# Final output path: per-tile transposes, quarter evacuation and quarter stores, with unused scalar-engine step code removed

A Trainium2 kernel in raw Bass, reviewed for correctness before it was run.

## The reference

~~~python
import math
import jax, jax.numpy as jnp
from jax import lax
import numpy as np
D_MODEL = 1024
BATCH = 1
SEQ = 256
DEPTH = 2
CONF_WIDTH = 512
CONF_KERNEL = 31
SSM_D_INNER = 1024
SSM_HEADDIM = 64
SSM_HEADS = SSM_D_INNER // SSM_HEADDIM
SSM_GROUPS = 2
SSM_STATE = 128
SSM_CONV = 4
SSM_CHUNK = 128
SSM_XBC = SSM_D_INNER + 2 * SSM_GROUPS * SSM_STATE
ATTN_HEADS = 8
ATTN_HEAD_DIM = 64
ATTN_WIDTH = ATTN_HEADS * ATTN_HEAD_DIM
MOBA_BLOCK = 256
MOBA_TOPK = 3
MOBA_Q_CHUNK = 64
FFN_DENSE = 2816
N_EXPERTS = 8
MOE_TOPK = 2
FFN_EXPERT = 3584
N_BRANCHES = 3
EPS = 1e-6
IN_SPLITS = (2 * CONF_WIDTH, SSM_D_INNER, SSM_XBC, SSM_HEADS, 3 * ATTN_WIDTH, N_BRANCHES * D_MODEL)
IN_WIDTH = 2 * CONF_WIDTH + SSM_D_INNER + SSM_XBC + SSM_HEADS + 3 * ATTN_WIDTH + N_BRANCHES * D_MODEL
kernel_name = 'hybrid_conformer_ssd_moba_moe_block'
def _split(a, sizes):
    idx = np.cumsum(np.array(sizes))[:-1].tolist()
    return jnp.split(a, idx, axis=-1)
def _rmsnorm(x, w):
    xf = x.astype(jnp.float32)
    y = xf * lax.rsqrt(jnp.mean(xf * xf, axis=-1, keepdims=True) + EPS)
    return (y * w.astype(jnp.float32)).astype(x.dtype)
def _layernorm(x, w, b):
    xf = x.astype(jnp.float32)
    mu = jnp.mean(xf, axis=-1, keepdims=True)
    xc = xf - mu
    y = xc * lax.rsqrt(jnp.mean(xc * xc, axis=-1, keepdims=True) + EPS)
    return (y * w.astype(jnp.float32) + b.astype(jnp.float32)).astype(x.dtype)
def _causal_dwconv(x, w, b):
    k = w.shape[0]
    y = lax.conv_general_dilated(
        x, w[:, None, :].astype(x.dtype), window_strides=(1,), padding=((k - 1, 0),),
        dimension_numbers=('NWC', 'WIO', 'NWC'), feature_group_count=x.shape[-1])
    return y + b
def _swiglu(h, wg, wu, wd):
    return (jax.nn.silu(h @ wg) * (h @ wu)) @ wd
def _ssd(x, dt, a, bm, cm, d_skip):
    bsz, s, h, p = x.shape
    g, n = bm.shape[2], bm.shape[3]
    r = h // g
    lc = SSM_CHUNK
    nc = s // lc
    xr = x.reshape(bsz, nc, lc, g, r, p)
    dtr = dt.reshape(bsz, nc, lc, g, r)
    br = bm.reshape(bsz, nc, lc, g, n)
    cr = cm.reshape(bsz, nc, lc, g, n)
    ad = (dtr * a.reshape(g, r)).astype(jnp.float32).transpose(0, 3, 4, 1, 2)
    a_cum = jnp.cumsum(ad, axis=-1)
    xdt = xr * dtr[..., None]
    causal = jnp.tril(jnp.ones((lc, lc), dtype=bool))
    seg = a_cum[..., :, None] - a_cum[..., None, :]
    lmat = jnp.where(causal, jnp.exp(jnp.where(causal, seg, 0.0)), 0.0)
    cb = jnp.einsum('bclgn,bcsgn->bgcls', cr, br)
    y_diag = jnp.einsum('bgrcls,bcsgrp->bclgrp', cb[:, :, None] * lmat, xdt)
    decay_states = jnp.exp(a_cum[..., -1:] - a_cum)
    states = jnp.einsum('bcsgn,bgrcs,bcsgrp->bcgrpn', br, decay_states, xdt)
    chunk_decay = jnp.exp(a_cum[..., -1])
    def step(hstate, inp):
        s_c, d_c = inp
        return hstate * d_c[..., None, None] + s_c, hstate
    h0 = jnp.zeros((bsz, g, r, p, n), dtype=states.dtype)
    _, prev = lax.scan(step, h0, (jnp.moveaxis(states, 1, 0), jnp.moveaxis(chunk_decay, -1, 0)))
    y_off = jnp.einsum('bclgn,cbgrpn,bgrcl->bclgrp', cr, prev, jnp.exp(a_cum))
    y = y_diag + y_off + xr * d_skip.reshape(g, r)[:, :, None]
    return y.reshape(bsz, s, h * p)
def _gated_group_rmsnorm(y, z, w):
    gz = (y * jax.nn.silu(z)).astype(jnp.float32)
    shp = gz.shape
    gg = gz.reshape(shp[:-1] + (SSM_GROUPS, shp[-1] // SSM_GROUPS))
    gg = gg * lax.rsqrt(jnp.mean(gg * gg, axis=-1, keepdims=True) + EPS)
    return (gg.reshape(shp) * w.astype(jnp.float32)).astype(y.dtype)
def _moba(q, k, v):
    bsz, s, h, dh = q.shape
    nb = -(-s // MOBA_BLOCK)
    pad = nb * MOBA_BLOCK - s
    k_eff = min(MOBA_TOPK, nb)
    scale = ATTN_HEAD_DIM ** -0.5
    qt = q.transpose(0, 2, 1, 3)
    kt = jnp.pad(k.transpose(0, 2, 1, 3), ((0, 0), (0, 0), (0, pad), (0, 0)))
    vt = jnp.pad(v.transpose(0, 2, 1, 3), ((0, 0), (0, 0), (0, pad), (0, 0)))
    kb = kt.reshape(bsz, h, nb, MOBA_BLOCK, dh)
    vb = vt.reshape(bsz, h, nb, MOBA_BLOCK, dh)
    kmean = jnp.mean(kb.astype(jnp.float32), axis=3)
    bi = jnp.arange(bsz)[:, None, None, None]
    hi = jnp.arange(h)[None, :, None, None]
    def chunk(i):
        q0 = i * MOBA_Q_CHUNK
        blk = q0 // MOBA_BLOCK
        qc = lax.dynamic_slice_in_dim(qt, q0, MOBA_Q_CHUNK, axis=2)
        qpos = q0 + jnp.arange(MOBA_Q_CHUNK)
        gate = jnp.einsum('bhqd,bhnd->bhqn', qc.astype(jnp.float32), kmean)
        gate = jnp.where(jnp.arange(nb) < blk, gate, -jnp.inf)
        _, top_i = lax.top_k(gate, k_eff)
        valid = jnp.arange(k_eff) < blk
        kg = kb[bi, hi, top_i]
        vg = vb[bi, hi, top_i]
        s_sel = jnp.einsum('bhqd,bhqjkd->bhqjk', qc, kg).astype(jnp.float32) * scale
        s_sel = jnp.where(valid[:, None], s_sel, -jnp.inf)
        s_sel = s_sel.reshape(bsz, h, MOBA_Q_CHUNK, k_eff * MOBA_BLOCK)
        k_own = lax.dynamic_slice_in_dim(kt, blk * MOBA_BLOCK, MOBA_BLOCK, axis=2)
        v_own = lax.dynamic_slice_in_dim(vt, blk * MOBA_BLOCK, MOBA_BLOCK, axis=2)
        kpos = blk * MOBA_BLOCK + jnp.arange(MOBA_BLOCK)
        s_own = jnp.einsum('bhqd,bhkd->bhqk', qc, k_own).astype(jnp.float32) * scale
        s_own = jnp.where(kpos[None, :] <= qpos[:, None], s_own, -jnp.inf)
        prob = jax.nn.softmax(jnp.concatenate([s_sel, s_own], axis=-1), axis=-1).astype(v.dtype)
        p_sel = prob[..., :k_eff * MOBA_BLOCK].reshape(bsz, h, MOBA_Q_CHUNK, k_eff, MOBA_BLOCK)
        p_own = prob[..., k_eff * MOBA_BLOCK:]
        return (jnp.einsum('bhqjk,bhqjkd->bhqd', p_sel, vg)
                + jnp.einsum('bhqk,bhkd->bhqd', p_own, v_own))
    out = lax.map(chunk, jnp.arange(s // MOBA_Q_CHUNK))
    return out.transpose(1, 0, 3, 2, 4).reshape(bsz, s, h * dh)
def _token_mixer(h, w_in, conf_conv_w, conf_conv_b, conf_ln_w, conf_ln_b, conf_out,
                 ssm_conv_w, ssm_conv_b, ssm_dt_bias, ssm_A_log, ssm_D, ssm_norm_w, ssm_out,
                 attn_out, mix_out):
    bsz, s, _ = h.shape
    proj = h @ w_in
    conf_in, z, xbc, dt_raw, qkv, gate_in = _split(proj, IN_SPLITS)
    val, glu_gate = jnp.split(conf_in, 2, axis=-1)
    u = _causal_dwconv(val * jax.nn.sigmoid(glu_gate), conf_conv_w, conf_conv_b)
    u = jax.nn.silu(_layernorm(u, conf_ln_w, conf_ln_b))
    out_a = u @ conf_out
    xbc = jax.nn.silu(_causal_dwconv(xbc, ssm_conv_w, ssm_conv_b))
    xs, bm, cm = _split(xbc, (SSM_D_INNER, SSM_GROUPS * SSM_STATE, SSM_GROUPS * SSM_STATE))
    dt = jax.nn.softplus((dt_raw + ssm_dt_bias).astype(jnp.float32))
    a = -jnp.exp(ssm_A_log.astype(jnp.float32))
    y = _ssd(xs.reshape(bsz, s, SSM_HEADS, SSM_HEADDIM), dt, a,
             bm.reshape(bsz, s, SSM_GROUPS, SSM_STATE), cm.reshape(bsz, s, SSM_GROUPS, SSM_STATE), ssm_D)
    out_b = _gated_group_rmsnorm(y.astype(h.dtype), z, ssm_norm_w) @ ssm_out
    q, k, v = [t.reshape(bsz, s, ATTN_HEADS, ATTN_HEAD_DIM) for t in jnp.split(qkv, 3, axis=-1)]
    out_c = _moba(q, k, v).astype(h.dtype) @ attn_out
    g_a, g_b, g_c = jnp.split(jax.nn.sigmoid(gate_in), 3, axis=-1)
    return (g_a * out_a + g_b * out_b + g_c * out_c) @ mix_out
def _moe(h, router_w, router_b, wg, wu, wd):
    logits = (h @ router_w + router_b).astype(jnp.float32)
    top_v, top_i = lax.top_k(logits, MOE_TOPK)
    top_w = jax.nn.softmax(top_v, axis=-1)
    gates = jnp.sum(top_w[..., None] * jax.nn.one_hot(top_i, N_EXPERTS, dtype=jnp.float32), axis=-2)
    gates = gates.astype(h.dtype)
    out = jnp.zeros_like(h)
    for e in range(N_EXPERTS):
        out = out + gates[..., e:e + 1] * _swiglu(h, wg[e], wu[e], wd[e])
    return out
def setup_inputs(seed: int = 0) -> dict:
    key = jax.random.key(seed)
    ks = jax.random.split(key, 40)
    f32 = jnp.float32
    L = DEPTH
    n_dense = (DEPTH + 1) // 2
    n_moe = DEPTH // 2
    def nrm(k, shape, scale):
        return jax.random.normal(k, shape, f32) * scale
    dt0 = jnp.exp(jax.random.uniform(ks[14], (L, SSM_HEADS), f32, math.log(1e-3), math.log(1e-1)))
    return {
        'x': nrm(ks[0], (BATCH, SEQ, D_MODEL), 1.0),
        'c': nrm(ks[1], (BATCH, D_MODEL), 1.0),
        'norm1_w': 1.0 + nrm(ks[2], (L, D_MODEL), 0.02),
        'norm2_w': 1.0 + nrm(ks[3], (L, D_MODEL), 0.02),
        'ada_w': nrm(ks[4], (L, D_MODEL, 6 * D_MODEL), D_MODEL ** -0.5),
        'ada_b': nrm(ks[5], (L, 6 * D_MODEL), 0.01),
        'w_in': nrm(ks[6], (L, D_MODEL, IN_WIDTH), D_MODEL ** -0.5),
        'conf_conv_w': nrm(ks[7], (L, CONF_KERNEL, CONF_WIDTH), CONF_KERNEL ** -0.5),
        'conf_conv_b': nrm(ks[8], (L, CONF_WIDTH), 0.01),
        'conf_ln_w': 1.0 + nrm(ks[9], (L, CONF_WIDTH), 0.02),
        'conf_ln_b': nrm(ks[10], (L, CONF_WIDTH), 0.01),
        'conf_out': nrm(ks[11], (L, CONF_WIDTH, D_MODEL), CONF_WIDTH ** -0.5),
        'ssm_conv_w': nrm(ks[12], (L, SSM_CONV, SSM_XBC), SSM_CONV ** -0.5),
        'ssm_conv_b': nrm(ks[13], (L, SSM_XBC), 0.01),
        'ssm_dt_bias': dt0 + jnp.log(-jnp.expm1(-dt0)),
        'ssm_A_log': jnp.log(jax.random.uniform(ks[15], (L, SSM_HEADS), f32, 1.0, 16.0)),
        'ssm_D': 1.0 + nrm(ks[16], (L, SSM_HEADS), 0.02),
        'ssm_norm_w': 1.0 + nrm(ks[17], (L, SSM_D_INNER), 0.02),
        'ssm_out': nrm(ks[18], (L, SSM_D_INNER, D_MODEL), SSM_D_INNER ** -0.5),
        'attn_out': nrm(ks[19], (L, ATTN_WIDTH, D_MODEL), ATTN_WIDTH ** -0.5),
        'mix_out': nrm(ks[20], (L, D_MODEL, D_MODEL), D_MODEL ** -0.5),
        'ffn_w_gate': nrm(ks[21], (n_dense, D_MODEL, FFN_DENSE), D_MODEL ** -0.5),
        'ffn_w_up': nrm(ks[22], (n_dense, D_MODEL, FFN_DENSE), D_MODEL ** -0.5),
        'ffn_w_down': nrm(ks[23], (n_dense, FFN_DENSE, D_MODEL), FFN_DENSE ** -0.5),
        'moe_router_w': nrm(ks[24], (n_moe, D_MODEL, N_EXPERTS), D_MODEL ** -0.5),
        'moe_router_b': nrm(ks[25], (n_moe, N_EXPERTS), 0.01),
        'moe_w_gate': nrm(ks[26], (n_moe, N_EXPERTS, D_MODEL, FFN_EXPERT), D_MODEL ** -0.5),
        'moe_w_up': nrm(ks[27], (n_moe, N_EXPERTS, D_MODEL, FFN_EXPERT), D_MODEL ** -0.5),
        'moe_w_down': nrm(ks[28], (n_moe, N_EXPERTS, FFN_EXPERT, D_MODEL), FFN_EXPERT ** -0.5),
        'final_norm_w': 1.0 + nrm(ks[29], (D_MODEL,), 0.02),
    }
def reference(x, c, norm1_w, norm2_w, ada_w, ada_b, w_in, conf_conv_w, conf_conv_b, conf_ln_w,
              conf_ln_b, conf_out, ssm_conv_w, ssm_conv_b, ssm_dt_bias, ssm_A_log, ssm_D, ssm_norm_w,
              ssm_out, attn_out, mix_out, ffn_w_gate, ffn_w_up, ffn_w_down, moe_router_w, moe_router_b,
              moe_w_gate, moe_w_up, moe_w_down, final_norm_w):
    c_act = jax.nn.silu(c)
    for l in range(DEPTH):
        mod = c_act @ ada_w[l] + ada_b[l]
        sh1, sc1, g1, sh2, sc2, g2 = [m[:, None, :] for m in jnp.split(mod, 6, axis=-1)]
        h = _rmsnorm(x, norm1_w[l]) * (1.0 + sc1) + sh1
        mix = _token_mixer(h, w_in[l], conf_conv_w[l], conf_conv_b[l], conf_ln_w[l], conf_ln_b[l],
                           conf_out[l], ssm_conv_w[l], ssm_conv_b[l], ssm_dt_bias[l], ssm_A_log[l],
                           ssm_D[l], ssm_norm_w[l], ssm_out[l], attn_out[l], mix_out[l])
        x = x + g1 * mix
        h = _rmsnorm(x, norm2_w[l]) * (1.0 + sc2) + sh2
        if l % 2 == 0:
            j = l // 2
            f = _swiglu(h, ffn_w_gate[j], ffn_w_up[j], ffn_w_down[j])
        else:
            j = l // 2
            f = _moe(h, moe_router_w[j], moe_router_b[j], moe_w_gate[j], moe_w_up[j], moe_w_down[j])
        x = x + g2 * f
    return _rmsnorm(x, final_norm_w)
_drawn_inputs = setup_inputs
def setup_inputs(seed=0):
    import zlib
    import numpy as np
    out = dict(_drawn_inputs(seed))
    spreads = {}
    factors = {'conf_conv_b': 8.0,
     'conf_ln_b': 8.0,
     'ssm_conv_b': 13.065,
     'ssm_D': 16.803,
     'final_norm_w': 8.587,
     'conf_ln_w': 2.794,
     'ssm_norm_w': 2.67}
    for name, (base, spread) in spreads.items():
        noise = np.random.default_rng([zlib.crc32(name.encode()), seed]).standard_normal(out[name].shape)
        drawn = base * np.exp(spread * noise) if base else spread * noise
        out[name] = __import__('jax').numpy.asarray(drawn.astype(out[name].dtype))
    for name, factor in factors.items():
        out[name] = (out[name] * factor).astype(out[name].dtype)
    return out
~~~

## The kernel before

This version passed the check below.

Parts that the change does not touch are left out, as marked.

~~~python
import concourse.bass as bass
from concourse import mybir
from contextlib import ExitStack
P = 128
D_MODEL, SEQ, DEPTH = 1024, 256, 2
KT = D_MODEL // P
TT = SEQ // P
CONF_WIDTH, CONF_TAPS = 512, 31
CT = CONF_WIDTH // P
HEADS_S, GROUPS = 16, 2
DI = 1024
XT = 12
SSM_TAPS = 4
HEADS_A, DH = 8, 64
IN_WIDTH = 8208
DT_COL = 3584
FFN_DENSE, FFN_EXPERT, EXPERTS = 2816, 3584, 8
EPS = 1e-6
NEG = -1e30
PADC = CONF_TAPS - 1
VAL, GLU, Z, XBC, Q, K, V, GATE = 0, 4, 8, 16, 28, 32, 36, 40
W_CHUNKS = 32
LOOPED = 12
ADA_CHUNKS = 24
ADA_FIRST = 8
SLOTS = 6
ADA_SLOTS = 2
ADA_BANK = (3, 6)
HALF = 64
SIZES = (HALF, 128, 160, 192, 256)
GD, GE = FFN_DENSE // 256, FFN_EXPERT // 256
R_N1, R_N2, R_ADA, R_CB, R_LW, R_LB, R_SB, R_SN, R_FN = 0, 8, 16, 64, 68, 72, 76, 88, 96
ROWS = 104
def ring_plan():
    order = []
    for l in range(DEPTH):
        order += [("w", l, n) for n in range(W_CHUNKS)]
        order += [("conf", l, a) for a in range(2)] + [("attn", l, a) for a in range(2)]
# ... lines 39 to 53 left out
def trunk(nc, x, c, norm1_w, norm2_w, ada_w, ada_b, w_in, conf_conv_w, conf_conv_b, conf_ln_w, conf_ln_b, conf_out,
# ... lines 55 to 58 left out
    ALU, ACT, AX = mybir.AluOpType, mybir.ActivationFunctionType, mybir.AxisListType
    ds = bass.ds
    ORDER, PLAN, LAST, FILLS = ring_plan()
    moe_w_gate, moe_w_up, moe_w_down = moe_w_gate[0], moe_w_up[0], moe_w_down[0]
    ctx = ExitStack()
    with ctx:
        def sb(name, shape, dt=fp32):
            return ctx.enter_context(nc.sbuf_tensor(name, shape, dt))
        def sem(name):
            return ctx.enter_context(nc.semaphore(name))
# ... lines 69 to 86 left out
        slot_f = sb("slot_f", [P, SEQ])
        pcol = sb("pcol", [P, DEPTH, ROWS])
        cwcol = sb("cwcol", [P, DEPTH, CONF_TAPS * CT])
        swcol = sb("swcol", [P, DEPTH, SSM_TAPS * XT])
        ccol = sb("ccol", [P, KT])
        dcol = sb("dcol", [P, DEPTH, KT])
        dtb = sb("dtb", [P, DEPTH, HEADS_S])
        alog = sb("alog", [P, DEPTH, HEADS_S])
        wdt = sb("wdt", [P, DEPTH, KT, HEADS_S])
        rw = sb("rw", [P, KT, EXPERTS])
        rb = sb("rb", [P, EXPERTS])
# ... lines 98 to 109 left out
        ps = ctx.enter_context(nc.psum_tensor("ps", [P, 8, 512], fp32))
# ... lines 111 to 126 left out
        pgT = proj[:, 42:44, :]
        o_tm = proj[:, 48:56, :].rearrange("p (t a) n -> p t (a n)", t=TT)
        csq = cpad[:, :, 0:SEQ]
        crow = b_tm[0:KT, 0, :]
# ... lines 131 to 145 left out
        x_in_s = sem("x_loaded")
        par_s = [sem(f"params_loaded{l}") for l in range(DEPTH)]
        cst_s = sem("consts_made")
        pcst = sem("pool_step")
# ... lines 150 to 158 left out
        nx_s = sem("normed_tiles")
        h_s = sem("h_ready")
        c_in_s = sem("c_loaded")
        ctr_s = sem("c_transposed")
# ... lines 163 to 222 left out
        gn_s = sem("group_normed")
        gate_s = sem("gates_sigmoid")
        om_s = sem("out_mm")
        mg_s = sem("merge_step")
        htr_s = sem("h_transposed")
        htm_s = sem("h_tm_ready")
        lg_s = sem("logits_mm")
        mk_s = sem("masks_ready")
        re_s = sem("router_exp_in")
        rx_s = sem("router_exp")
        cum_s = sem("slots_mm")
        rk_s = sem("slots_ready")
        p_s = sem("gather_matrix")
        pg_s = sem("scatter_matrix")
        c_s = sem("aux_bank_mm")
        cf_s = sem("aux_bank_free")
        gu_s = sem("gate_up_mm")
        sil_s = sem("silu_ready")
        hm_s = sem("h_mid_ready")
        dn_s = sem("down_mm")
        ht_s = sem("h_small_transposed")
        hte_s = sem("h_small_T_ready")
        ye_s = sem("y_evacuated")
        fin_s = sem("final_transposed")
        o_s = sem("out_ready")
        od_s = sem("out_stored")
        vst = sem("vector_step")
        ast = sem("scalar_step")
        CV0 = 1
        HM0 = 2
        DN0 = 2
        CF0 = 2
        def released(key):
            kind, l, a = key
            if kind == "w":
                return proj_s, W_CHUNKS * l + a + 1
            if kind == "conf":
                return om_s, 16 * l + 2 * a + 2
            if kind == "attn":
                return om_s, 16 * l + 4 + 2 * a + 2
            if kind == "ssm":
                return om_s, 16 * l + 8 + a + 1
            if kind == "mix":
                return om_s, 16 * l + 12 + a + 1
            if kind in "gu":
                return gu_s, 2 * a + 2
            return dn_s, DN0 + a + 1
        def slot_of(key):
            s, n, _ = PLAN[key]
            return s, 16 * n
        def wide(s):
            return ring[:, s, :].rearrange("p (k n) -> p k n", k=8)
        def half(s):
            return ring[:, s, :].rearrange("p (k n) -> p k n", k=4)
        def rows2(s):
# ... lines 278 to 291 left out
        def _(sp):
            def columns(w, col, width):
                return w[:, col:col + width].rearrange("(k p) n -> p k n", p=P)
            sp.dma_start(crow, c[0].rearrange("(m p) -> m p", p=P)).then_inc(c_in_s, 16)
            for a in range(ADA_FIRST):
                if a == 2:
                    sp.dma_start(x_in[:, 0, :], x[0, 0:P, :]).then_inc(x_in_s, 16)
                    sp.dma_start(x_in[:, 1, :], x[0, P:2 * P, :]).then_inc(x_in_s, 16)
                if a == ADA_FIRST - 1:
                    sp.wait_ge(aacc_s, 1)
                sp.dma_start(ada_first[a].rearrange("p (k n) -> p k n", k=KT), columns(ada_w[0], 256 * a, 256)
                             ).then_inc(afirst[a], 16)
            for key in ORDER:
                kind, l, a = key
                s, _, before = PLAN[key]
                if before is not None:
                    sp.wait_ge(*released(before))
                if kind == "w":
                    src, dst = columns(w_in[l], 256 * a + (HEADS_S if 256 * a >= DT_COL else 0), 256), wide(s)
# ... lines 311 to 321 left out
                    src, dst = columns(ffn_w_up[0], 256 * a, 256), wide(s)
                else:
                    src, dst = ffn_w_down[0][256 * a:256 * a + 256, :].rearrange("(j p) n -> p j n", p=P), rows2(s)
                sp.dma_start(dst, src).then_inc(full[s], 16)
            for s in range(6):
                sp.wait_ge(*released(LAST[s]))
            def expert_loads(e, g, b):
                sp.wait_ge(gu_s, e * (2 * GE) + g * 2 + 2 * GD - 2)
                col = g * 256
                sp.dma_start(wide(b), moe_w_gate[ds(e, 1)].rearrange("e (k p) n -> p (e k) n", p=P)[:, :, ds(col, 256)]
                             ).then_inc(full[b], 16)
                sp.dma_start(wide(2 + b), moe_w_up[ds(e, 1)].rearrange("e (k p) n -> p (e k) n", p=P)[:, :, ds(col, 256)]
                             ).then_inc(full[2 + b], 16)
            def expert_down(e, g, b):
                sp.wait_ge(dn_s, e * GE + g + DN0 + GD - 1)
                q = e * GE + g
                sp.dma_start(rows2(4 + b), moe_w_down.rearrange("e r n -> (e r) n")[ds(q * 256, 256), :]
                             .rearrange("(j p) n -> p j n", p=P)).then_inc(full[4 + b], 16)
            with sp.Fori(0, EXPERTS) as e:
                expert_loads(e, 0, 0)
                expert_loads(e, 1, 1)
                expert_down(e, 0, 0)
                with sp.Fori(1, GE // 2) as i:
                    for b in range(2):
                        expert_loads(e, i * 2 + b, b)
                        expert_down(e, i * 2 + b - 1, 1 - b)
                expert_down(e, GE - 1, 1)
            for t in range(TT):
                sp.wait_ge(o_s, 2 * t + 2)
                sp.dma_start(out[0, t * P:(t + 1) * P, :], o_tm[:, t, :]).then_inc(od_s, 16)
            sp.wait_ge(od_s, 16 * TT)
        @block.gpsimd
        def _(pool):
            g = nc.gpsimd
            g.memset(ident[:, :], 0.0).then_inc(pcst, 1)
            pool.wait_ge(pcst, 1)
            g.affine_select(out=ident[:, :], in_=ident[:, :], compare_op=ALU.not_equal, fill=1.0, base=0,
                            pattern=[[-1, P]], channel_multiplier=1).then_inc(cst_s, 1)
            g.memset(ones[:, :], 1.0).then_inc(pcst, 1)
            g.memset(amask[:, :], 0.0).then_inc(pcst, 1)
            g.iota(slot_i[:, :], pattern=[[1, SEQ]], base=0, channel_multiplier=0).then_inc(pcst, 1)
            pool.wait_ge(pcst, 4)
            g.affine_select(out=triu[:, :], in_=ones[:, :], compare_op=ALU.is_ge, fill=0.0, base=0,
                            pattern=[[1, P]], channel_multiplier=-1).then_inc(cst_s, 1)
            g.affine_select(out=striu[:, :], in_=ones[:, :], compare_op=ALU.is_gt, fill=0.0, base=0,
                            pattern=[[1, P]], channel_multiplier=-1).then_inc(cst_s, 1)
            for c0 in (0, 256):
                g.affine_select(out=amask[:, c0:c0 + P], in_=amask[:, c0:c0 + P], compare_op=ALU.is_ge, fill=NEG,
                                base=0, pattern=[[-1, P]], channel_multiplier=1).then_inc(cst_s, 1)
            g.tensor_copy(slot_f[:, :], slot_i[:, :]).then_inc(cst_s, 1)
            g.memset(cpad[:, :, :], 0.0).then_inc(cst_s, 1)
            def ada_load(n):
                i = n - ADA_FIRST
                l, a, slot = n // ADA_CHUNKS, n % ADA_CHUNKS, (n + 1) % ADA_SLOTS
                if i < ADA_SLOTS:
                    pool.wait_ge(aacc_s, (2, ADA_FIRST)[i])
                else:
                    pool.wait_ge(apool_s, i - ADA_SLOTS + 1)
                g.dma_start(aring[:, slot, :].rearrange("p (k n) -> p k n", k=KT),
                            ada_w[l][:, 256 * a:256 * a + 256].rearrange("(k p) n -> p k n", p=P)
                            ).then_inc(afull[slot], 16)
            steps = 0
            for n in range(ADA_FIRST, ADA_FIRST + ADA_SLOTS):
                ada_load(n)
            pool.wait_ge(ccol_s, 1)
            for n in range(ADA_FIRST, DEPTH * ADA_CHUNKS):
                a, slot = n % ADA_CHUNKS, (n + 1) % ADA_SLOTS
                if n == ADA_CHUNKS:
# ... lines 390 to 393 left out
                for half_k in (4, 2, 1):
                    last.then_inc(pstep, 1)
                    steps += 1
                    pool.wait_ge(pstep, steps)
                    dst = w[:, 0:half_k, :] if half_k > 1 else aacc[:, a, :].unsqueeze(1)
                    last = g.tensor_tensor(dst, w[:, 0:half_k, :], w[:, half_k:2 * half_k, :], ALU.add)
                last.then_inc(apool_s, 1)
                if n + ADA_SLOTS < DEPTH * ADA_CHUNKS:
                    ada_load(n + ADA_SLOTS)
        CONSTS = 7
# ... lines 404 to 423 left out
        N_PARAMS = [15, 15 + 2]
        @block.tensor
        def _(pe):
            mm = nc.tensor.matmul
            pe.wait_ge(cst_s, 1)
            pe.wait_ge(c_in_s, 16)
            nc.tensor.transpose(ps[:, 7, 0:KT], crow, ident[0:KT, 0:KT]).then_inc(ctr_s, 1)
            pe.wait_ge(x_in_s, 32)
            for m in range(KT):
                for t in range(TT):
                    last = nc.tensor.transpose(ps[:, m // 2, (m % 2) * SEQ + t * P:(m % 2) * SEQ + (t + 1) * P],
                                               x_in[:, t, m * P:(m + 1) * P], ident[:, :])
            last.then_inc(xtr_s, 1)
            pe.wait_ge(cst_s, CONSTS)
            def param_columns(l):
                pe.wait_ge(par_s[l], 16 * N_PARAMS[l])
                nc.tensor.transpose(ps[:, 5 + l, 0:ROWS], prow[0:ROWS, l, :], ident[0:ROWS, 0:ROWS])
                nc.tensor.transpose(ps[:, 5 + l, 128:128 + CONF_TAPS * CT], cwrow[0:CONF_TAPS * CT, l, :],
                                    ident[0:CONF_TAPS * CT, 0:CONF_TAPS * CT])
                nc.tensor.transpose(ps[:, 5 + l, 256:256 + SSM_TAPS * XT], swrow[0:SSM_TAPS * XT, l, :],
                                    ident[0:SSM_TAPS * XT, 0:SSM_TAPS * XT]).then_inc(prow_s, 1)
            def norm_sums(ni):
# ... lines 446 to 450 left out
            def ada_transpose(l, q):
# ... lines 452 to 458 left out
                for j in range(4):
                    last = nc.tensor.transpose(ps[:, ADA_BANK[l] + q % 2, j * P:(j + 1) * P],
                                               aacc[:, 2 * q + j // 2, (j % 2) * P:(j % 2 + 1) * P], ident[:, :])
                last.then_inc(atr_s, 1)
# ... lines 463 to 476 left out
            def probs_transpose(l, h):
                pe.wait_ge(pr_s, HEADS_A * l + h + 1)
                for i in range(3):
                    last = nc.tensor.transpose(ps[:, 5 + h % 2, i * P:(i + 1) * P], sc[:, h % 2, (0, 1, 2)[i] * P:
                                               ((0, 1, 2)[i] + 1) * P], ident[:, :])
                last.then_inc(ptr_s, 1)
# ... lines 483 to 500 left out
            def y_batch(l, k):
# ... lines 502 to 513 left out
                last.then_inc(y_s, 1)
            def out_pair(l, idx, s, view, kk, cols, rhs):
                pair = 16 * l + idx
                if pair >= 2:
                    pe.wait_ge(mg_s, pair - 1)
                for j in range(2):
                    for k in range(kk):
                        last = mm(ps[:, idx % 2, j * SEQ:(j + 1) * SEQ], view(s)[:, k, (cols + j) * P:(cols + j + 1) * P],
                                  rhs[:, k, :], start=(k == 0), stop=(k == kk - 1))
                last.then_inc(om_s, 1)
            def gate_up(g_slot, u_slot, j, x_src, n, first=False):
                for w, c0 in ((g_slot, 0), (u_slot, SEQ)):
                    for k in range(KT):
                        if first and w == g_slot:
                            pe.wait_ge(h_s, KT + k + 1)
                        last = mm(ps[:, j, c0:c0 + n], wide(w)[:, k, j * P:(j + 1) * P], x_src[:, k, 0:n],
                                  start=(k == 0), stop=(k == KT - 1))
                last.then_inc(gu_s, 1)
            def down(slot, b, n, first, stop):
# ... lines 533 to 540 left out
                last.then_inc(dn_s, 1)
            for l in range(DEPTH):
                norm_sums(2 * l)
                if l == 0:
# ... lines 545 to 547 left out
                for t in range(TT):
                    for k in range(KT):
                        if t == 0:
                            pe.wait_ge(h_s, 2 * KT * l + k + 1)
                        last = mm(ps[:, 2, 256 + t * HEADS_S:256 + (t + 1) * HEADS_S], hT[:, k, t * P:(t + 1) * P],
                                  wdt[:, l, k, :], start=(k == 0), stop=(k == KT - 1))
# ... lines 554 to 574 left out
                for t in range(TT):
                    for q in range(2):
                        for m in range(4):
                            last = nc.tensor.transpose(ps[:, 3 + 2 * t + q, m * P:(m + 1) * P],
                                                       xc[:, 4 * q + m, t * P:(t + 1) * P], ident[:, :])
                        last.then_inc(xst_s, 1)
# ... lines 581 to 600 left out
                for i in range(12):
                    w_next(20 + i)
                    if i == 0:
# ... lines 604 to 611 left out
                        for t in range(TT):
                            for m in range(4):
                                last = nc.tensor.transpose(ps[:, 5 + t, m * P:(m + 1) * P],
                                                           proj[:, V + m, t * P:(t + 1) * P], ident[:, :])
                            last.then_inc(vt_s, 1)
# ... lines 617 to 670 left out
                if l == 0:
# ... lines 672 to 692 left out
                    for m in range(KT):
                        pe.wait_ge(cf_s, m + 1)
                        for t in range(TT):
                            last = nc.tensor.transpose(ps[:, 6 + m % 2, t * P:(t + 1) * P],
                                                       ysb[:, t, m * P:(m + 1) * P], ident[:, :])
                        last.then_inc(c_s, 1)
            for t in range(TT):
                for k in range(KT):
                    if t == 0:
                        pe.wait_ge(h_s, 3 * KT + k + 1)
                    last = mm(ps[:, 0, t * EXPERTS:(t + 1) * EXPERTS], hT[:, k, t * P:(t + 1) * P], rw[:, k, :],
                              start=(k == 0), stop=(k == KT - 1))
            last.then_inc(lg_s, 1)
            for t in range(TT):
                for m in range(KT):
                    last = nc.tensor.transpose(ps[:, 2 + 2 * t + m // 4, (m % 4) * P:(m % 4 + 1) * P],
                                               hT[:, m, t * P:(t + 1) * P], ident[:, :])
                last.then_inc(htr_s, 1)
# ... lines 711 to 717 left out
            C_BASE, PER = KT, 1 + 2 * KT
# ... lines 719 to 739 left out
            with pe.Fori(0, EXPERTS) as e:
# ... lines 741 to 744 left out
                def small_expert():
# ... lines 746 to 755 left out
                    def group_down(gi, b, tiles, groups, first, stop):
                        pe.wait_ge(hm_s, tiles + HM0)
                        nc.tensor.transpose(ps[:, 4 + b, 0:P], hsm[:, b, :], ident[:, :]).then_inc(ht_s, 1)
                        pe.wait_ge(full[4 + b], gi * 16 + 16 * FILLS[4 + b] + 16)
                        pe.wait_ge(hte_s, groups)
# ... lines 761 to 809 left out
                                group_down(half_e + i - 1, 1, T0 + i * 4, False, False)
                            else:
                                group_down(half_e + i, 0, T0 + i * 4 + 2, False, False)
                    prepare(n)
                    group_down(half_e + GE // 2 - 1, 1, T0 + 2 * GE, False, True)
                def scatter_before():
                    pe.wait_ge(ye_s, e + 1)
                    by_size(pe, before, lambda slots: scatter(slots, e * PER + CF0 + C1 - 1))
                def prepare(n):
                    slot_tiles = (n + P - 1) // P
                    pe.wait_ge(pg_s, e + 1)
                    pe.wait_ge(cf_s, e * PER + CF0 + C1 + KT)
                    for st in range(slot_tiles):
                        for t in range(TT):
                            last = nc.tensor.transpose(ps[:, 6, st * SEQ + t * P:st * SEQ + (t + 1) * P],
                                                       pg_m[:, t, st * P:(st + 1) * P], ident[:, :])
                    last.then_inc(c_s, 1)
                    pe.wait_ge(p_s, e + 2)
                    with pe.If(after <= P):
                        gather(e * PER + CF0 + C1 + KT, P)
                    with pe.Else():
                        gather(e * PER + CF0 + C1 + KT, SEQ)
                by_size(pe, count, expert)
            last_count = pe.value_load(cnt[0:1, EXPERTS:EXPERTS + 1], min_val=0, max_val=SEQ)
            pe.wait_ge(ye_s, EXPERTS + 1)
            by_size(pe, last_count, lambda slots: scatter(slots, PER * EXPERTS + CF0 + C1 - 1))
            norm_sums(2 * DEPTH)
            pe.wait_ge(h_s, (2 * DEPTH + 1) * KT)
            for t in range(TT):
                for m in range(KT):
                    last = nc.tensor.transpose(ps[:, 4 + 2 * t + m // 4, (m % 4) * P:(m % 4 + 1) * P],
                                               hT[:, m, t * P:(t + 1) * P], ident[:, :])
                    if m % 4 == 3:
                        last.then_inc(fin_s, 1)
        @block.scalar
        def _(act):
            a_ = nc.scalar.activation
            steps = [0]
            def then_wait(ins):
                steps[0] += 1
                ins.then_inc(ast, 1)
                act.wait_ge(ast, steps[0])
            def norm_squares(ni):
                for i in range(KT // 2):
                    if ni == 0:
                        act.wait_ge(x_s, 1)
                    elif ni % 2:
                        act.wait_ge(mg_s, 8 * (ni - 1) + 12 + i + 1)
                    elif ni == 2:
                        act.wait_ge(cf_s, CF0 + 2 * i + 2)
                    else:
                        act.wait_ge(cf_s, CF0 + 2 * KT + (1 + 2 * KT) * EXPERTS + 2 * i + 2)
                    a_(sq[:, 2 * i:2 * i + 2, :], xT[:, 2 * i:2 * i + 2, :], ACT.Square).then_inc(sq_s, 1)
            act.wait_ge(ctr_s, 1)
            a_(ccol[:, :], ps[:, 7, 0:KT], ACT.Silu).then_inc(ccol_s, 1)
            for l in range(DEPTH):
                for dst, src in param_loads(l):
                    act.dma_start(dst, src).then_inc(par_s[l], 16)
                if l == 0:
                    act.wait_ge(xtr_s, 1)
                    for b in range(4):
                        last = a_(xT[:, 2 * b:2 * b + 2, :], ps[:, b, :].rearrange("p (a b) -> p a b", a=2), ACT.Copy)
                    last.then_inc(x_s, 1)
                    norm_squares(0)
            def norm(ni):
                if ni:
                    norm_squares(ni)
                act.wait_ge(var_s, ni + 1)
                a_(rs[:, 1, :], rs[:, 0, :], ACT.Sqrt).then_inc(sd_s, 1)
            def shift(ni, factor, shift_cols):
                for m in range(KT):
                    act.wait_ge(nx_s, KT * ni + m + 1)
                    a_(hT[:, m, :], sq[:, m, :], ACT.Identity, bias=shift_cols[:, m:m + 1],
                       scale=factor[:, m:m + 1]).then_inc(h_s, 1)
            def evac(l, n):
                act.wait_ge(proj_s, W_CHUNKS * l + n + 1)
                a_(proj[:, 2 * n:2 * n + 2, :], ps[:, n % 2, :].rearrange("p (a b) -> p a b", a=2),
                   ACT.Copy).then_inc(ev_s, 1)
            def evac_y(n):
                if n == HALF:
                    for hf in range(2):
                        last = a_(ysb[0:HALF, 0, hf * 512:(hf + 1) * 512], ps[HALF * hf:HALF * (hf + 1), 2, :], ACT.Copy)
                    last.then_inc(ye_s, 1)
                    return
                for t in range((n + P - 1) // P):
                    rows = min(P, n - t * P)
                    for hf in range(2):
                        src = ps[0:rows, 2 + 2 * t + hf, :] if rows > HALF else ps[HALF * hf:HALF * hf + rows, 4, :]
                        last = a_(ysb[0:rows, t, hf * 512:(hf + 1) * 512], src, ACT.Copy)
                last.then_inc(ye_s, 1)
            for l in range(DEPTH):
                norm(2 * l)
                shift(2 * l, acolw[:, 0, :], modc[:, 0:KT])
# ... lines 903 to 921 left out
                for q in range(4):
                    act.wait_ge(xst_s, 5 * l + q + 1)
                    a_(xs_tm[:, q // 2, (q % 2) * 512:(q % 2 + 1) * 512], ps[:, 3 + q, :],
                       ACT.Copy).then_inc(xse_s, 1)
                act.wait_ge(xst_s, 5 * l + 5)
                a_(b_tm[:, :, :], ps[:, 7, 0:SEQ].rearrange("p (a b) -> p a b", a=2), ACT.Copy).then_inc(xse_s, 1)
                act.wait_ge(acs_s, l + 1)
                a_(dec[:, 1, :], dec[:, 0, :], ACT.Exp).then_inc(dcy_s, 1)
# ... lines 930 to 942 left out
                for i in range(12):
# ... lines 944 to 953 left out
                    if i == 0:
                        for t in range(TT):
                            act.wait_ge(vt_s, 2 * l + t + 1)
                            a_(v_tm[:, t, :], ps[:, 5 + t, :], ACT.Copy).then_inc(vtm_s, 1)
                    if 1 <= i <= 4:
                        for h in (2 * i - 2, 2 * i - 1):
                            act.wait_ge(ptr_s, HEADS_A * l + h + 1)
                            a_(pT[:, h % 2, :], ps[:, 5 + h % 2, 0:384], ACT.Copy).then_inc(pte_s, 1)
                    if i == 4:
                        for g in range(GROUPS):
                            act.wait_ge(stt_s, 2 * l + g + 1)
                            a_(prev[:, g, :], ps[:, 5 + g, :], ACT.Copy).then_inc(prev_s, 1)
                lmat_exp(7)
                act.wait_ge(ev_s, 2 + W_CHUNKS * (l + 1))
# ... lines 968 to 983 left out
            for t in range(TT):
                act.wait_ge(htr_s, t + 1)
                for hf in range(2):
                    last = a_(h_tm[:, t, hf * 512:(hf + 1) * 512], ps[:, 2 + 2 * t + hf, :], ACT.Copy)
                last.then_inc(htm_s, 1)
            act.wait_ge(re_s, 1)
            a_(rt[:, 8, :, 1:2], rt[:, 8, :, 0:1], ACT.Exp).then_inc(rx_s, 1)
            act.wait_ge(rk_s, 2)
            with act.Fori(0, EXPERTS) as e:
                count = act.value_load(cnt[0:1, ds(e + 1, 1)], min_val=0, max_val=SEQ)
                def expert(n):
                    if n == HALF:
                        with act.Fori(0, GE // 2) as i:
                            for b in range(2):
                                act.wait_ge(gu_s, e * (2 * GE) + i * 4 + 2 * GD + 2 * b + 2)
                                for j in range(2):
                                    a_(sil[:, b, HALF * j:HALF * (j + 1)], ps[:, b, HALF * j:HALF * (j + 1)],
                                       ACT.Silu).then_inc(sil_s, 1)
                        act.wait_ge(dn_s, e * GE + DN0 + GD + GE)
                        evac_y(n)
                        return
                    with act.Fori(0, GE) as i:
                        for j in range(2):
                            act.wait_ge(gu_s, e * (2 * GE) + i * 2 + 2 * GD + j + 1)
                            a_(sil[:, j, 0:n], ps[:, j, 0:n], ACT.Silu).then_inc(sil_s, 1)
                    act.wait_ge(dn_s, e * GE + DN0 + GD + GE)
                    evac_y(n)
                by_size(act, count, expert)
            norm(2 * DEPTH)
            for m in range(KT):
                act.wait_ge(nx_s, KT * 2 * DEPTH + m + 1)
                a_(hT[:, m, :], sq[:, m, :], ACT.Copy, scale=pcol[:, 0, R_FN + m:R_FN + m + 1]).then_inc(h_s, 1)
            for q in range(2 * TT):
                act.wait_ge(fin_s, q + 1)
                a_(o_tm[:, q // 2, (q % 2) * 512:(q % 2 + 1) * 512], ps[:, 4 + q, :], ACT.Copy).then_inc(o_s, 1)
        @block.vector
        def _(dve):
            v = nc.vector
            steps = [0]
            def then_wait(ins):
                steps[0] += 1
                ins.then_inc(vst, 1)
                dve.wait_ge(vst, steps[0])
            for s, n in ((ev_s, 2), (cv_s, CV0), (hm_s, HM0), (dn_s, DN0), (cf_s, CF0)):
                dve.sem_inc(s, n)
            v.memset(key9[:, :, EXPERTS:EXPERTS + 1], -1.0)
            v.memset(gate9[:, :, EXPERTS:EXPERTS + 1], 0.0)
            then_wait(v.memset(cntf[:, :], 0.0))
            dve.wait_ge(ccol_s, 1)
            def bc(ap, n):
                return ap.unsqueeze(1).broadcast_to([P, n, ap.shape[-1]])
            def ada_pair(a):
                for k in range(KT):
                    for i in (a, a + 1):
                        w = ada_first[i].rearrange("p (k n) -> p k n", k=KT)[:, k, :]
                        if k == 0:
                            dve.wait_ge(afirst[i], 16)
                            ins = v.tensor_scalar(aacc[:, i, :], w, ccol[:, 0:1], None, ALU.mult)
                        else:
                            dve.wait_ge(vst, steps[0] - (0 if i > a and k == KT - 1 else 1))
                            ins = v.scalar_tensor_tensor(aacc[:, i, :], w, ccol[:, k:k + 1], aacc[:, i, :],
                                                         ALU.mult, ALU.add)
                        if k < KT - 1:
                            steps[0] += 1
                            ins.then_inc(vst, 1)
                        else:
                            ins.then_inc(aacc_s, 1)
            def modulation(l, q0, q1):
                for q in range(q0, q1):
# ... lines 1053 to 1130 left out
            def params(l):
# ... lines 1132 to 1137 left out
                for hh in range(2):
                    p0 = DH * hh
                    v.tensor_copy(dcol[p0:p0 + DH, l, :], dall[p0:p0 + DH, l, hh:HEADS_S:2])
            for l in range(DEPTH):
                if l == 0:
                    rms_inverse(0)
# ... lines 1144 to 1284 left out
            R = [rt[:, i, :, :] for i in range(20)]
# ... lines 1286 to 1307 left out
            for t in range(TT):
                last = v.tensor_scalar(p_m[:, t, :], slot_f[:, :], key9[:, t, 0:1], None, ALU.is_equal)
            last.then_inc(p_s, 1)
            v.memset(pgT[:, :, :], 0.0)
            for m in range(KT):
                dve.wait_ge(c_s, KT + m + 1)
                v.tensor_copy(xg[:, m, :], ps[:, 6 + (m + 1) % 2, 0:SEQ]).then_inc(cf_s, 1)
            dve.wait_ge(rx_s, 1)
            then_wait(v.tensor_scalar(rt[:, 8, :, 2:3], rt[:, 8, :, 1:2], 1.0, None, ALU.add))
            then_wait(v.reciprocal(rt[:, 8, :, 3:4], rt[:, 8, :, 2:3]))
            then_wait(v.tensor_tensor(rt[:, 8, :, 4:5], rt[:, 8, :, 1:2], rt[:, 8, :, 3:4], ALU.mult))
            then_wait(v.tensor_tensor(R[13], R[10], rt[:, 8, :, 3:4].broadcast_to([P, TT, EXPERTS]), ALU.mult))
            then_wait(v.tensor_tensor(R[14], R[11], rt[:, 8, :, 4:5].broadcast_to([P, TT, EXPERTS]), ALU.mult))
            then_wait(v.tensor_tensor(gate9[:, :, 0:EXPERTS], R[13], R[14], ALU.add))
            C1, PER = 2 * KT, 1 + 2 * KT
            def merge(products):
                for m in range(KT):
                    dve.wait_ge(c_s, products(m))
                    v.scalar_tensor_tensor(xT[:, m, :], ps[:, 6 + (m + 1) % 2, 0:SEQ], modc[:, 40 + m:41 + m],
                                           xT[:, m, :], ALU.mult, ALU.add).then_inc(cf_s, 1)
            with dve.Fori(0, EXPERTS) as e:
                count = dve.value_load(cnt[0:1, ds(e + 1, 1)], min_val=0, max_val=SEQ)
                after = dve.value_load(cnt[0:1, ds(e + 2, 1)], min_val=0, max_val=SEQ)
                for t in range(TT):
                    v.tensor_scalar(p_m[:, t, :], slot_f[:, :], key9[:, t, ds(e + 1, 1)], None, ALU.is_equal)
                    last = v.tensor_scalar(pg_m[:, t, :], slot_f[:, :], key9[:, t, ds(e, 1)], gate9[:, t, ds(e, 1)],
                                           ALU.is_equal, ALU.mult)
                    if t == 0:
                        continue
                last.then_inc(pg_s, 1)
                dve.wait_ge(pg_s, e + 1)
                dve.sem_inc(p_s, 1)
                def small_hidden():
                    def multiply(b, tiles, groups):
                        dve.wait_ge(dn_s, groups + 1)
                        dve.wait_ge(sil_s, tiles + 2)
                        for j in range(2):
                            v.tensor_tensor(hsm[:, b, HALF * j:HALF * (j + 1)], sil[:, b, HALF * j:HALF * (j + 1)],
                                            ps[:, b, P + HALF * j:P + HALF * (j + 1)], ALU.mult).then_inc(hm_s, 1)
                    def evacuate(b, groups):
                        dve.wait_ge(ht_s, groups)
                        v.tensor_copy(hm[:, b, 0, 0:P], ps[:, 4 + b, 0:P]).then_inc(hte_s, 1)
                    T0 = e * (2 * GE) + 2 * GD
                    G0 = e * GE
                    multiply(0, T0, G0 + GD)
                    multiply(1, T0 + 2, G0 + GD + 1)
                    merge_before()
                    evacuate(0, G0 + 1)
                    with dve.Fori(1, GE // 2) as i:
                        multiply(0, T0 + i * 4, G0 + i * 2 + GD)
                        evacuate(1, G0 + i * 2)
                        multiply(1, T0 + i * 4 + 2, G0 + i * 2 + GD + 1)
                        evacuate(0, G0 + i * 2 + 1)
                    prepared(HALF)
                    evacuate(1, G0 + GE)
                def expert(n):
# ... lines 1364 to 1399 left out
            dve.wait_ge(cf_s, CF0 + C1 + PER * EXPERTS + KT)
            rms(2 * DEPTH)
_INS = ['x', 'c', 'norm1_w', 'norm2_w', 'ada_w', 'ada_b', 'w_in', 'conf_conv_w', 'conf_conv_b', 'conf_ln_w',
        'conf_ln_b', 'conf_out', 'ssm_conv_w', 'ssm_conv_b', 'ssm_dt_bias', 'ssm_A_log', 'ssm_D', 'ssm_norm_w',
        'ssm_out', 'attn_out', 'mix_out', 'ffn_w_gate', 'ffn_w_up', 'ffn_w_down', 'moe_router_w', 'moe_router_b',
        'moe_w_gate', 'moe_w_up', 'moe_w_down', 'final_norm_w']
def kernel(**inputs):
# ... lines 1407 to 1411 left out
    for name in _INS:
        a = np.ascontiguousarray(inputs[name])
        arrays[f"in_{name}"] = a
        args.append(nc.dram_tensor(f"in_{name}", a.shape, mybir.dt.from_np(a.dtype), kind="ExternalInput").ap())
    out = nc.dram_tensor("out_0", (1, SEQ, D_MODEL), mybir.dt.float32, kind="ExternalOutput").ap()
# ... lines 1417 to 1420 left out
~~~

## The change

The tail of the kernel transposes the final normed activations back to token order and stores them. The change lets the tensor engine start on each feature tile as soon as the scalar engine has scaled it, instead of waiting for all eight. It regroups the four PSUM banks so that the first half of the features is finished for both token tiles first, and stores the result in four quarters so that DMA overlaps the remaining evacuation. Some helper code that no longer has a use is also dropped.

~~~diff
--- before.py
+++ after.py
@@ -246,9 +246,8 @@
         fin_s = sem("final_transposed")
         o_s = sem("out_ready")
         od_s = sem("out_stored")
         vst = sem("vector_step")
-        ast = sem("scalar_step")
         CV0 = 1
         HM0 = 2
         DN0 = 2
         CF0 = 2
@@ -345,12 +344,13 @@
                     for b in range(2):
                         expert_loads(e, i * 2 + b, b)
                         expert_down(e, i * 2 + b - 1, 1 - b)
                 expert_down(e, GE - 1, 1)
-            for t in range(TT):
-                sp.wait_ge(o_s, 2 * t + 2)
-                sp.dma_start(out[0, t * P:(t + 1) * P, :], o_tm[:, t, :]).then_inc(od_s, 16)
-            sp.wait_ge(od_s, 16 * TT)
+            for q in range(2 * TT):
+                sp.wait_ge(o_s, q + 1)
+                t, cols = q % 2, slice((q // 2) * 512, (q // 2 + 1) * 512)
+                sp.dma_start(out[0, t * P:(t + 1) * P, cols], o_tm[:, t, cols]).then_inc(od_s, 16)
+            sp.wait_ge(od_s, 16 * 2 * TT)
         @block.gpsimd
         def _(pool):
             g = nc.gpsimd
             g.memset(ident[:, :], 0.0).then_inc(pcst, 1)
@@ -833,23 +833,18 @@
             last_count = pe.value_load(cnt[0:1, EXPERTS:EXPERTS + 1], min_val=0, max_val=SEQ)
             pe.wait_ge(ye_s, EXPERTS + 1)
             by_size(pe, last_count, lambda slots: scatter(slots, PER * EXPERTS + CF0 + C1 - 1))
             norm_sums(2 * DEPTH)
-            pe.wait_ge(h_s, (2 * DEPTH + 1) * KT)
-            for t in range(TT):
-                for m in range(KT):
-                    last = nc.tensor.transpose(ps[:, 4 + 2 * t + m // 4, (m % 4) * P:(m % 4 + 1) * P],
+            for m in range(KT):
+                pe.wait_ge(h_s, 2 * DEPTH * KT + m + 1)
+                for t in range(TT):
+                    last = nc.tensor.transpose(ps[:, 4 + 2 * (m // 4) + t, (m % 4) * P:(m % 4 + 1) * P],
                                                hT[:, m, t * P:(t + 1) * P], ident[:, :])
                     if m % 4 == 3:
                         last.then_inc(fin_s, 1)
         @block.scalar
         def _(act):
             a_ = nc.scalar.activation
-            steps = [0]
-            def then_wait(ins):
-                steps[0] += 1
-                ins.then_inc(ast, 1)
-                act.wait_ge(ast, steps[0])
             def norm_squares(ni):
                 for i in range(KT // 2):
                     if ni == 0:
                         act.wait_ge(x_s, 1)
@@ -1014,9 +1009,9 @@
                 act.wait_ge(nx_s, KT * 2 * DEPTH + m + 1)
                 a_(hT[:, m, :], sq[:, m, :], ACT.Copy, scale=pcol[:, 0, R_FN + m:R_FN + m + 1]).then_inc(h_s, 1)
             for q in range(2 * TT):
                 act.wait_ge(fin_s, q + 1)
-                a_(o_tm[:, q // 2, (q % 2) * 512:(q % 2 + 1) * 512], ps[:, 4 + q, :], ACT.Copy).then_inc(o_s, 1)
+                a_(o_tm[:, q % 2, (q // 2) * 512:(q // 2 + 1) * 512], ps[:, 4 + q, :], ACT.Copy).then_inc(o_s, 1)
         @block.vector
         def _(dve):
             v = nc.vector
             steps = [0]
@@ -1331,10 +1326,8 @@
                 for t in range(TT):
                     v.tensor_scalar(p_m[:, t, :], slot_f[:, :], key9[:, t, ds(e + 1, 1)], None, ALU.is_equal)
                     last = v.tensor_scalar(pg_m[:, t, :], slot_f[:, :], key9[:, t, ds(e, 1)], gate9[:, t, ds(e, 1)],
                                            ALU.is_equal, ALU.mult)
-                    if t == 0:
-                        continue
                 last.then_inc(pg_s, 1)
                 dve.wait_ge(pg_s, e + 1)
                 dve.sem_inc(p_s, 1)
                 def small_hidden():
~~~

## The check

The check is the build for the chip, then a run in the instruction-level simulator with its race detector on. The run must end, and the outputs must be finite and agree with the reference within bounds. The ways it can end:

A. it passes
B. a data race: two accesses to the same memory (SBUF, PSUM or DRAM) that nothing orders, a PSUM bank conflict among them
C. a semaphore race: a wait that different increments can meet, or an increment or clear that is not ordered with a wait and can change what the wait sees
D. deadlock or hang: instructions wait on each other for ever, whether the build finds the cycle, the simulator stops, or the run times out
E. NaN or inf turns up in an output or on the way
F. wrong values: finite, but they differ from the reference by more than the check allows
G. a read of memory that was never written or still holds another tile's data, or an access out of bounds
H. the build refuses the kernel: no space, an operand or instruction that the hardware rules do not allow, or a check of the builder such as low-precision accumulation
I. the chip stops the program with an error

## The review, before the run

**Bank and column mapping.** PE now writes `ps[:, 4 + 2 * (m // 4) + t, (m % 4) * P:...]`.
- Bank 4 holds t=0, m=0..3, and bank 5 holds t=1, m=0..3.
- Bank 6 holds t=0, m=4..7, and bank 7 holds t=1, m=4..7.

ACT evacuates bank `4 + q` to `o_tm[:, q % 2, (q // 2) * 512:...]`, so q=0..3 maps to (t0, low), (t1, low), (t0, high), (t1, high). SP uses `t, cols = q % 2, slice((q // 2) * 512, ...)`. All three agree. Each bank receives 4×128 = 512 fp32, exactly one bank.

**`fin_s`.** The increment is under `if m % 4 == 3` inside the t loop. It fires at (3,0), (3,1), (7,0) and (7,1), giving values 1 to 4 in the order of banks 4, 5, 6, 7. Matmuls complete in order, so value q+1 means bank 4+q is full. ACT waits for `q + 1`, four waits against four increments. While ACT reads bank 4+q, PE can only be writing a higher bank, so no bank is shared.

**`h_s`.** Each of five norms adds KT=8. The last one runs from 32 to 40, and PE waits for `2 * DEPTH * KT + m + 1`, which is 33 to 40. ACT increments after writing `hT[:, m, :]`, and PE reads only that m. ACT's later writes go to other m. The router matmul already uses this per-tile wait (`3 * KT + k + 1`).

**What the weaker wait gives up.** PE may now write banks 4 and 5 once `h_s` is 33 instead of 40. The work that can still be running is DVE's multiplies into `sq` and ACT's `sq` to `hT` copies. ACT's copies are visibly SBUF only; DVE's multiply is not shown.
- `norm` keeps the variance and its root in `rs`, an SBUF tensor, so the PSUM sums are read before `var_s` and hence before the first `nx_s`.
- The last merges out of banks 6 and 7 are covered by `dve.wait_ge(cf_s, CF0 + C1 + PER * EXPERTS + KT)`, value 162, and by ACT's equal wait in `norm_squares`.
- The `evac_y` reads of banks 2 to 5 are covered by `pe.wait_ge(ye_s, EXPERTS + 1)`.

If the inverse root were read from a PSUM bank in 4..7 for every tile, this would race. The body of `rms` is not shown, but the `rs` operands speak against it.

**`o_tm` (alias of `proj[:, 48:56]`).** ACT still writes it after its own eight hT copies and after `fin_s`. Earlier PE users of that storage precede `fin_s` in PE order, as before. SP reads quarter q after `o_s >= q + 1`, and later ACT writes touch other quarters.

**Stores.** Four DMAs add 16 each to `od_s`, and the only wait is `16 * 2 * TT` = 64, the full total. No intermediate wait can be met by mixed partial increments. The DRAM quarters are disjoint. Quarters 0 and 2 interleave by row (2 KiB each of a 4 KiB row), so only a detector that used bounding ranges would object. Every element of `out` is written once.

**PSUM bits.** Every transpose is a single write with nothing accumulated. Clearing bits in a bank leaves the earlier columns' data intact, so alternating between banks 4 and 5 is harmless.

**Removed code.** `if t == 0: continue` was the last statement of its loop body, so removing it changes nothing. `ast`, `steps` and `then_wait` on ACT have no visible user. A hidden user would fail at build with a NameError.

**Numerics.** The same operations run on the same operands in fp32. Shapes, dtypes and slices are legal.

The least trusted place is PE's earlier entry into banks 4 to 7, because the bodies of `norm_sums` and `rms` are not shown. The removed ACT helper comes second.

Chances: A 93, B 2.5, C 0.5, D 0.5, E 0.3, F 0.7, G 0.5, H 1.8, I 0.2.

Forecast: A

## The result

The version passed the check.

## Which parts matter

Each of these was run through the same check:

- the change without its part at lines 349 to 352 (from `for t in range(TT):`) of the kernel before: failed with a data race ("RaceCondition: Single-core race (core 0) / READ(proj) without proper synchronization with prior op WRITE(proj) which is Activation instruction #574, but this READ is only synchronized with Activation instructions through #573. The current op is SDMA packets on HWDGE queue of SP (qSPDynamicHW) engines 0,1,2,3,4,5,6,7,8,9,10,11,12,13,14,15 (#468 on engine 0). / Prior Instruction I-7308 : ACT Activation wait:S[final_transposed]>=3 out=[dt.float32@proj_set+12800:[[16384, 128], [1, 512]]] in=[dt.float32@ps_set+3072:[[4096, 128], [1, 512]], 0, 1, 0] func=Activ")
- the change without its part at lines 837 to 840 (from `pe.wait_ge(h_s, (2 * DEPTH + 1) * KT)`) of the kernel before: gave wrong values ("output 0 (1, 256, 1024): relative error 9.944e-01 (under 2e-2 is asked for); farthest at (0, 211, 304): 47.40190124511719 for -40.80227279663086")

## Why

Three engines must agree on one permutation of the output quarters, and after the change they do.

**PE side.** `ps[:, 4 + 2 * (m // 4) + t, ...]` fills bank 4 with (t0, low), bank 5 with (t1, low), bank 6 with (t0, high) and bank 7 with (t1, high). `fin_s` rises at (m, t) = (3,0), (3,1), (7,0), (7,1), so value q+1 stands for bank 4+q.

**ACT side.** It waits for `q + 1`, reads `ps[:, 4 + q, :]` and writes `o_tm[:, q % 2, (q // 2) * 512:...]`, the same four quarters in the same order.

The run without the PE part shows what happens when these two differ. The old PE loop puts (t0, high) in bank 5 and (t1, low) in bank 6, while the new ACT line files bank 5 as (t1, low) and bank 6 as (t0, high). Two quarters change places.

All semaphore counts still match, so that run reported wrong values and no race. The farthest element, (0, 211, 304), is row 83 of tile 1 in the low half, which lies inside an exchanged quarter.

**SP side.** Each store waits for `o_s` at `q + 1` and reads only that quarter.

The run without this part kept the old wait, `2 * t + 2`, and stored a whole token tile. For t=0 the wait is 2, which q=0 and q=1 meet. By then (t0, low) and (t1, low) are written, and (t0, high) is not.

The tool names the missing writer. It is the activation waiting on `final_transposed` at 3, hence q=2, reading `ps_set+3072`, which is 6 × 512 and so bank 6. It writes `proj_set+12800`, which is 48 × 256 + 512, the high half of tile 0. The store was ordered only through the instruction before it.

**The earlier start of PE.** `pe.wait_ge(h_s, 2 * DEPTH * KT + m + 1)` asks for 33 to 40, and ACT raises `h_s` after each `hT[:, m, :]`. The transpose reads only that m. Had the wait lacked the `+ 1`, PE could read a tile ACT had not finished (not run).

The weaker wait also lets PE write banks 4 and 5 while ACT still scales later tiles. ACT's copies there go from `sq` to `hT` and touch no PSUM. The readers of the last expert's banks are ordered before by `ye_s`, by `cf_s` and through the norm. The full version passed with the race detector on, so it found no conflict there.

**Placing the increment.** The `if m % 4 == 3` stays inside the t loop, giving four increments for four waits. Moved outside, it would give two, and ACT would stop at its wait for 3 (not run).

**Completion.** Four stores add 64 to `od_s`, and the one wait is `16 * 2 * TT` = 64. The stores write disjoint blocks of `out`, and together cover it once.

**Removed code.** The `continue` ended its loop body, so its removal has no effect. The version builds and runs without `ast` and ACT's `then_wait`.

**Not settled.** No run isolates the per-tile `h_s` wait from the bank order, since both belong to one tested part. The bodies of `norm_sums` and `rms` are not printed, so their clearance from banks 4 to 7 rests on the pass. No timing is shown.

## On a chip

The Trainium skill's PSUM page says two engines on one bank and quadrant at once raise an error and can corrupt data. By the code PE has moved to a higher bank, or has finished, whenever ACT reads bank 4+q, so no collision between these two is expected in this tail. No chip run is shown, so both this and any gain from the earlier stores remain untested on hardware.

## The review in hindsight

The review was right. The deciding step was writing out the bank contents for PE, the `o_tm` quarter for ACT and the `t, cols` pair for SP, and finding "All three agree."

The two runs with a part left out break exactly that agreement. One breaks it on the PE side, with exchanged quarters, and one on the SP side, with a store ahead of the third evacuation.

The review checked the SP order in one sentence, "SP reads quarter q after `o_s >= q + 1`". It did not say that the old whole-tile wait of 2 had become unsafe under the new evacuation order, which the first of those runs shows. That is an omission in the explanation and not an error in the result.

It ranked PE's earlier entry into banks 4 to 7 as the least trusted place and said openly that part of the argument was inferred from `rs`. The pass agrees with that inference. Its worry about row-interleaved DRAM quarters did not materialise.

## What to carry to other kernels

When the order of a producer's results is permuted, write the table of index against content for every engine down the line, because the counts can all match while the data is exchanged. Then recheck each counting wait: a threshold that meant "this tile is complete" under the old order can be met by pieces of two different tiles under the new one. The first slip showed up here as wrong values, the second as a race.
